# A change to a kernel

A Trainium2 kernel in Tile. Each change is traced through the code before it is run; then its result is given, and at the end why.

## The inputs

From the reference program:

~~~python
D_MODEL = 1024
BATCH = 1
SEQ = 256
DEPTH = 1
MEM_LEN = 256
GDN_HEADS = 4
GDN_DK = 128
GDN_DV = 128
GDN_CONV = 4
GDN_CHUNK = 64
SB_HEADS = 8
SB_DH = 64
SB_QBLOCK = 128
MEM_HEADS = 4
MEM_DH = 128
N_BRANCHES = 3
N_EXPERTS = 32
TOP_K = 4
D_FF = D_MODEL
SWIGLU_LIMIT = 7.0
SWIGLU_ALPHA = 1.702
MOE_BLOCK = 128
LN_EPS = 1e-5
NORM_EPS = 1e-6
DEEPNORM_ALPHA = (2 * DEPTH) ** 0.25
DEEPNORM_BETA = (8 * DEPTH) ** -0.25
GDN_QK = GDN_HEADS * GDN_DK
GDN_V = GDN_HEADS * GDN_DV
SB_W = SB_HEADS * SB_DH
MEM_W = MEM_HEADS * MEM_DH
GDN_CONV_CH = 2 * GDN_QK + GDN_V
IN_SIZES = (GDN_QK, GDN_QK, GDN_V, GDN_V, GDN_HEADS, GDN_HEADS, SB_W, SB_W, SB_W, MEM_W, N_BRANCHES * D_MODEL)
D_IN = sum(IN_SIZES)
kernel_name = 'hybrid_gdn_stickbreak_memxattn_moe_deepnorm'
_drawn_inputs = setup_inputs
def setup_inputs(seed: int = 0) -> dict:
    key = jax.random.key(seed)
    ks = jax.random.split(key, 24)
    f32 = jnp.float32
    nrm = lambda k, shape, scale: jax.random.normal(k, shape, f32) * scale
    dt = jnp.exp(jax.random.uniform(ks[5], (DEPTH, GDN_HEADS), f32, np.log(1e-3), np.log(1e-1)))
    return {
        'x': nrm(ks[0], (BATCH, SEQ, D_MODEL), 1.0),
        'mem': nrm(ks[1], (BATCH, MEM_LEN, D_MODEL), 1.0),
        'w_in': nrm(ks[2], (DEPTH, D_MODEL, D_IN), D_MODEL ** -0.5),
        'w_conv': nrm(ks[3], (DEPTH, GDN_CONV, GDN_CONV_CH), GDN_CONV ** -0.5),
        'a_log': jnp.log(jax.random.uniform(ks[4], (DEPTH, GDN_HEADS), f32, 1.0, 16.0)),
        'dt_bias': dt + jnp.log(-jnp.expm1(-dt)),
        'gdn_norm_w': 1.0 + nrm(ks[6], (DEPTH, GDN_DV), 0.01),
        'w_mem_kv': nrm(ks[7], (DEPTH, D_MODEL, 2 * MEM_W), D_MODEL ** -0.5),
        'w_p_gdn': nrm(ks[8], (DEPTH, GDN_V, D_MODEL), GDN_V ** -0.5),
        'w_p_sb': nrm(ks[9], (DEPTH, SB_W, D_MODEL), SB_W ** -0.5),
        'w_p_mem': nrm(ks[10], (DEPTH, MEM_W, D_MODEL), MEM_W ** -0.5),
        'w_o': nrm(ks[11], (DEPTH, D_MODEL, D_MODEL), D_MODEL ** -0.5 * DEEPNORM_BETA),
        'ln1_g': 1.0 + nrm(ks[12], (DEPTH, D_MODEL), 0.01),
        'ln1_b': nrm(ks[13], (DEPTH, D_MODEL), 0.01),
        'w_router': nrm(ks[14], (DEPTH, D_MODEL, N_EXPERTS), D_MODEL ** -0.5),
        'b_router': nrm(ks[15], (DEPTH, N_EXPERTS), 0.01),
        'w_gate_up': nrm(ks[16], (DEPTH, N_EXPERTS, D_MODEL, 2 * D_FF), D_MODEL ** -0.5),
        'b_gate_up': nrm(ks[17], (DEPTH, N_EXPERTS, 2 * D_FF), 0.01),
        'w_down': nrm(ks[18], (DEPTH, N_EXPERTS, D_FF, D_MODEL), D_FF ** -0.5 * DEEPNORM_BETA),
        'b_down': nrm(ks[19], (DEPTH, N_EXPERTS, D_MODEL), 0.01),
        'ln2_g': 1.0 + nrm(ks[20], (DEPTH, D_MODEL), 0.01),
        'ln2_b': nrm(ks[21], (DEPTH, D_MODEL), 0.01),
    }
def setup_inputs(seed=0):
    import zlib
    import numpy as np
    out = dict(_drawn_inputs(seed))
    spreads = {}
    factors = {'gdn_norm_w': 31.833,
     'ln1_g': 9.48,
     'ln1_b': 17.524,
     'b_router': 37.821,
     'b_gate_up': 21.418,
     'b_down': 41.865,
     'ln2_g': 200.0,
     'ln2_b': 191.577,
     'mem': 3.528,
     'w_mem_kv': 3.499,
     'w_p_mem': 3.706}
    for name, (base, spread) in spreads.items():
        noise = np.random.default_rng([zlib.crc32(name.encode()), seed]).standard_normal(out[name].shape)
        drawn = base * np.exp(spread * noise) if base else spread * noise
        out[name] = jnp.asarray(drawn.astype(out[name].dtype))
    for name, factor in factors.items():
        out[name] = (out[name] * factor).astype(out[name].dtype)
    return out
~~~

## The kernel

This version passes the check below. Parts that the changes do not touch are left out, as marked.

~~~python
import math
from contextlib import ExitStack
import concourse.bass as bass
import concourse.tile as tile
from concourse import mybir
from concourse._compat import with_exitstack
F32 = mybir.dt.float32
F32R = mybir.dt.float32r
I32 = mybir.dt.int32
U32 = mybir.dt.uint32
AF = mybir.ActivationFunctionType
OP = mybir.AluOpType
AX = mybir.AxisListType
PSUM = bass.MemoryType.PSUM
P = 128
T = 256
D = 1024
KT = D // P
NE = 32
CAP = 64
NRAW, NHL, NA, NB, XB, IFAT, LPP, Y1, Y2, Y3, SG, MG = 3, 3, 4, 3, 1, 13, 1, 3, 3, 3, 4, 2
# ... lines 22 to 26 left out
def tile_layer(ctx, tc, x, xT, memT, w_in, w_convT, a_log, dt_bias, gdn_norm_w, w_mem_kv, w_p_gdn, w_p_sb,
# ... lines 28 to 34 left out
    const = ctx.enter_context(tc.tile_pool(name="const", bufs=1))
    mo = ctx.enter_context(tc.tile_pool(name="moec", bufs=1))
    smal = ctx.enter_context(tc.tile_pool(name="smal", bufs=2))
    wraw = ctx.enter_context(tc.tile_pool(name="wraw", bufs=1))
    def ctile(shape, name, dt=F32, pool=const, tag=None, padded=None):
        return pool.tile(shape, dt, name=name, tag=tag or name, padded_shape=padded)
    V = {}
# ... lines 42 to 57 left out
    lp = ctx.enter_context(tc.tile_pool(name="lp", bufs=1))
    whl = ctx.enter_context(tc.tile_pool(name="whl", bufs=1))
# ... lines 60 to 69 left out
    def turn(pool, tag, n, shape, name, dt=F32, **kw):
        i = used.get(tag, 0)
        used[tag] = i + 1
        return pool.tile(shape, dt, name=name, tag=f"{tag}{i % n}", **kw)
    class Piece:
        def __init__(self, src, name, by="c", load=True):
            _, self.k, self.c = src.shape
            self.name, self.by, self.parts = name, by, []
            raw = turn(wraw, "raw", NRAW, [P, 2048], name)
# ... lines 79 to 81 left out
        def split(self):
# ... lines 83 to 86 left out
            hl = turn(whl, "hl", NHL, [P, 2, k, c], f"{self.name}s{h}", F32R, padded_shape=[P, 2, k, 1024 // k])
            nc.scalar.copy(hl[:, 0], src)
            V["split"] = nc.vector.tensor_tensor(hl[:, 1], src, hl[:, 0].bitcast(F32), OP.subtract)
            self.parts.append(hl)
        def cols(self, k, c0, c1):
            if self.by == "k":
                hl, k = self.parts[k * 2 // self.k], k % (self.k // 2)
            elif self.by == "c":
# ... lines 95 to 101 left out
    def split_to(src, hi, lo, name, nsplit, eng):
        raw = turn(wraw, "raw", NRAW, [P, 2048], name).rearrange("p (k c) -> p k c", c=T)
        st = KT // nsplit
        for q in range(nsplit):
            ks = slice(q * st, (q + 1) * st)
            eng.dma_start(raw[:, ks], src[:, ks])
            nc.scalar.copy(hi[:, ks], raw[:, ks])
            nc.vector.tensor_tensor(lo[:, ks], raw[:, ks], hi[:, ks].bitcast(F32), OP.subtract)
    def split_ps(ps, hi, lo):
        nc.scalar.copy(hi, ps)
        nc.vector.tensor_tensor(lo, ps, hi.bitcast(F32), OP.subtract)
    xh = ctile([P, KT, T], "xh", F32R, pool=lp)
    xl = ctile([P, KT, T], "xl", F32R, pool=lp)
    X = (xh, xl)
    def first_pieces(wsrc):
        xr = turn(wraw, "raw", NRAW, [P, KT, T], "xT")
        w = Piece(wsrc[:, :, 0:256], "wq0", load=False)
        hl = [turn(whl, "hl", NHL, [P, 2, KT, P], f"wq0s{h}", F32R) for h in range(2)]
        w.parts = hl
        xsrc = kview(xT)
        for q in range(4):
            ks = slice(2 * q, 2 * q + 2)
            nc.sync.dma_start(xr[:, ks], xsrc[:, ks])
            nc.sync.dma_start(w.raw[:, ks], wsrc[:, ks])
            for raw, hi, lo in ((xr[:, ks], xh[:, ks], xl[:, ks]),
                                (w.raw[:, ks, 0:P], hl[0][:, 0, ks], hl[0][:, 1, ks]),
                                (w.raw[:, ks, P:2 * P], hl[1][:, 0, ks], hl[1][:, 1, ks])):
                order(nc.scalar.copy(hi, raw), phase["load"])
                nc.vector.tensor_tensor(lo, raw, hi.bitcast(F32), OP.subtract)
# ... lines 131 to 143 left out
    ident = sel_mask("ident", [([[-1, P]], 0, 1, OP.is_equal)], const)
# ... lines 145 to 173 left out
    nc.gpsimd.tensor_tensor(ring[64], blk64, m32, OP.subtract)
    nc.gpsimd.tensor_tensor(m32, m32, m16, OP.subtract)
    nc.gpsimd.tensor_tensor(m16, m16, m8, OP.subtract)
    ring[32], ring[16] = m32, m16
    def chunks(name, full):
        m = ctile([P, 64], name, pool=ac)
        nc.gpsimd.tensor_tensor(m, full[:, 0:64], full[:, 64:P], OP.add)
        return m
    identc = chunks("identc", ident)
    trc = chunks("trc", triu64)
    stri64 = ctile([P, 64], "stri64", pool=ac)
    nc.gpsimd.tensor_tensor(stri64, trc, identc, OP.subtract)
    mneg = ctile([P, 64], "mneg", pool=ac)
    nc.gpsimd.tensor_scalar(mneg, trc, -NEG, NEG, op0=OP.mult, op1=OP.add)
# ... lines 188 to 212 left out
    def proj_T(xs, evac, name, n=KT, nm=2):
# ... lines 214 to 222 left out
    def proj_tok(xs, name, pc):
        def run(w):
# ... lines 225 to 227 left out
            for i in range(2):
                tsl = slice(i * P, (i + 1) * P)
                yield from acc3(ps[:, i * T:(i + 1) * T], lambda k: (xs[0][:, k, tsl], xs[1][:, k, tsl]),
                                lambda k: w.cols(k, 0, 256), KT)
            nc.scalar.copy(V[name][:, :, 256 * pc:256 * pc + 256], ps.rearrange("p (i c) -> p i c", i=2))
        return run
    def evac_to(dst, pc):
        def f(g, ps):
            nc.scalar.copy(dst[:, 2 * pc:2 * pc + 2, :].rearrange("p a b -> p (a b)"), ps)
        return f
    def z_evac(pc):
        def f(g, ps):
            if pc == 0:
                V["z"] = ctile([P, 4, T], "z", pool=wk, tag="sv")
            evac_to(V["z"], pc)(g, ps)
        return f
    def conv_evac(b, pc, cs, name):
        def evac(g, ps):
            for j in range(2):
# ... lines 247 to 250 left out
                nc.scalar.activation(dst, src, AF.Copy, scale=wcv[:, ct, 3:4])
                for sh in (1, 2, 3):
                    nc.vector.scalar_tensor_tensor(dst[:, sh:], src[:, :T - sh], wcv[:, ct, 3 - sh:4 - sh],
                                                   dst[:, sh:], op0=OP.mult, op1=OP.add)
# ... lines 255 to 266 left out
    ysb = ctile([P, 2, 4, T], "ysb", F32R, pool=lp)
# ... lines 268 to 270 left out
    def ab_piece(w):
        ps = psl("ps_ab")
        yield from acc3(ps[:, :T], lambda k: w.cols(k, 0, P), lambda k: (xh[:, k, :], xl[:, k, :]), KT)
        V["gabT"] = tmp.tile([P, T], F32, name="gabT", tag="t2", padded_shape=[P, 2 * T])
        nc.vector.tensor_copy(V["gabT"][0:8, :], ps[0:8, :T])
    def ab_post():
        yield
        ps = psl("ps_abt")
        for i in range(2):
            nc.tensor.transpose(ps[:, i * 8:(i + 1) * 8], V["gabT"][0:8, i * P:(i + 1) * P], ident[0:8, 0:8])
        ab3 = ps[:, :16].rearrange("p (i c) -> p i c", i=2)
        act(beta, ab3[:, :, 4:8], AF.Sigmoid)
        nc.vector.tensor_tensor(ga, ab3[:, :, 0:4], dtb[:, None, :].to_broadcast([P, 2, 4]), OP.add)
        yield
    CH = (slice(0, 64), slice(64, 128))
    def bc8(m):
        return m[:, None, :].to_broadcast([P, 8, 64])
    def gdn_chain():
# ... lines 289 to 292 left out
        act(spa, spa, AF.Ln, bias=one_c)
        nc.vector.tensor_scalar(spb, ga, 0.0, None, op0=OP.max)
        nc.vector.tensor_tensor(spa, spa, spb, OP.add)
        act(alog, alog, AF.Exp)
        gdec = ctile([P, 2, 4], "gdec", pool=wk)
        nc.vector.scalar_tensor_tensor(gdec, spa, -1.0, alog[:, None, :].to_broadcast([P, 2, 4]),
# ... lines 299 to 315 left out
        nc.vector.tensor_tensor(ekd, gcl[:, :, 4:8], ngc, OP.add)
# ... lines 317 to 322 left out
        for i in range(2):
            ps = psl(f"ps_gcb{i}")
            p3 = ps.rearrange("p (h t) -> p h t", h=4)
            for h in range(4):
                nc.tensor.matmul(p3[:, h, :], gdec[:, i, h:h + 1].to_broadcast([P, P]), triu64, start=True, stop=True)
            act(egb[:, i], p3, AF.Exp)
            for rows in CH:
                nc.vector.tensor_tensor(decT[rows, 4 * i:4 * i + 4, :], p3[rows, :, rows],
                                        mneg[rows, None, :].to_broadcast([64, 4, 64]), OP.add)
            yield
        nc.vector.tensor_tensor(decT, decT, ngc.rearrange("p i h -> p (i h)")[:, :, None].to_broadcast([P, 8, 64]), OP.add)
        act(decT, decT, AF.Exp)
        ps = psl("ps_bb")
        p3 = ps.rearrange("p (g t) -> p g t", g=8)
        for g in range(8):
            for rows in CH:
                nc.tensor.matmul(p3[rows, g, :], beta[rows, g // 4, g % 4:g % 4 + 1].to_broadcast([64, 64]),
                                 identc[rows, :], start=True, stop=True)
# ... lines 341 to 343 left out
        for src, kq, nm in ((ck, 0, "k"), (cq, 1, "q")):
            for hp in range(2):
# ... lines 346 to 353 left out
                act(rsf, ps, AF.Ln, bias=eps6)
                if kq:
                    act(rsf, rsf, AF.Exp, scale=-0.5, bias=lnq)
                else:
                    act(rsf, rsf, AF.Exp, scale=-0.5)
# ... lines 359 to 367 left out
        for i in range(2):
            ps = psl(f"ps_kt{i}")
            p3 = ps.rearrange("p (h t) -> p h t", h=4)
            for h in range(4):
                nc.tensor.transpose(p3[:, h, :], KQ[:, i, h, 0, :], ident)
            for h in range(4):
                nc.scalar.activation(Kp[:, i, h, :], p3[:, h, :], AF.Copy, scale=bege[:, i, h:h + 1])
# ... lines 375 to 378 left out
            for h in range(4):
                nc.tensor.transpose(p3[:, h, :], cv[:, h, i * P:(i + 1) * P], ident)
# ... lines 381 to 383 left out
        for i in range(2):
# ... lines 385 to 387 left out
            for h in range(4):
                for rows in CH:
                    nc.tensor.matmul(p4[rows, h], KQ[:, i, h, 0, rows], KQ[:, i, h, :, rows], start=True, stop=True)
            gs = slice(4 * i, 4 * i + 4)
            for rows in CH:
                nc.vector.tensor_tensor(B[rows, i, :, rows], p4[rows, :, 0, :], dbT[rows, gs, :], OP.mult)
            nc.vector.tensor_tensor(atT[:, gs, :], p4[:, :, 1, :], decT[:, gs, :], OP.mult)
# ... lines 395 to 400 left out
        def bc4(m):
            return m[:, None, :].to_broadcast([P, 4, P])
        YB = ctile([P, 2, 4, P], "YB", pool=wk1, tag="ck")
        A_ = ctile([P, 2, 4, P], "A", pool=wk1, tag="cq")
        def solve_steps(i):
            def t4(tag):
                return sv_pool.tile([P, 4, P], F32, name=f"{tag}{i}", tag=tag)
            def turned(dst, src, name):
                ps = psl(name)
                p3 = ps.rearrange("p (h t) -> p h t", h=4)
                for h in range(4):
                    nc.tensor.transpose(p3[:, h, :], src[:, h, :], ident)
                nc.scalar.copy(dst, p3)
                return dst
            A = turned(A_[:, i], B[:, i], f"ps_A{i}")
            NB, NA = t4("nB"), t4("nA")
# ... lines 417 to 419 left out
            nc.gpsimd.tensor_tensor(Y, bc4(ident), NB, OP.subtract)
            yield
            N2B, N2A = t4("n2B"), t4("n2A")
            nc.scalar.copy(N2B, mm4(f"pN2B{i}", NA, NB))
# ... lines 424 to 426 left out
            nc.scalar.copy(N4A, mm4(f"pN4A{i}", N2B, N2A))
            Yn = t4("y1")
            nc.vector.tensor_tensor(Yn, Y, mm4(f"pX{i}", N2A, Y), OP.add)
# ... lines 430 to 432 left out
            nc.vector.tensor_tensor(Yn, Y, mm4(f"pY{i}", N4A, Y), OP.add)
            Y = Yn
            yield
            for size, tg in ((16, "y1"), (32, "y0"), (64, "")):
# ... lines 437 to 439 left out
                G = t4("n2A")
                nc.scalar.copy(G, mm4(f"pG{size}{i}", UA, Y))
                yield
                Yn = t4(tg) if tg else YB[:, i]
                nc.vector.tensor_tensor(Yn, Y, mm4(f"pY{size}{i}", YA, G), OP.subtract)
# ... lines 445 to 450 left out
        for i in range(2):
            nc.scalar.copy(u[:, i], mm4(f"pu{i}", YB[:, i], Vp[:, i]))
# ... lines 453 to 456 left out
        for n in range(4):
            yield
            i, r0 = n // 2, 64 * (n % 2)
            rows = slice(r0, r0 + 64)
            if n == 0:
                vn = u[:, 0]
            else:
                ps = psl(f"ps_v{n}")
                p3 = ps.rearrange("p (h t) -> p h t", h=4)
                for h in range(4):
                    nc.tensor.matmul(p3[rows, h, :], wT[:, i, h, rows], S[:, h, :], start=True, stop=True)
                vn = sbp.tile([P, 4, P], F32, name=f"vn{n}", tag="rec", bufs=3)
                nc.vector.tensor_tensor(vn[rows], u[rows, i], p3[rows], OP.subtract)
# ... lines 470 to 472 left out
            for h in range(4):
                if n:
                    nc.tensor.matmul(p3[:, h, :], S[:, h, :], qg[:, i, h, rows], start=True, stop=False)
                nc.tensor.matmul(p3[:, h, :], vn[rows, h, :], atT[rows, 4 * i + h, :], start=(n == 0), stop=True)
            nc.scalar.copy(oT[:, :, n * 64:(n + 1) * 64], p3)
            if n < 3:
                ps = psl(f"ps_s{n}")
                p3 = ps.rearrange("p (h t) -> p h t", h=4)
                for h in range(4):
                    nc.tensor.matmul(p3[:, h, :], kd[rows, i, h, :], vn[rows, h, :], start=True, stop=True)
# ... lines 483 to 485 left out
                else:
                    for h in range(4):
                        nc.vector.scalar_tensor_tensor(S2[:, h, :], S[:, h, :], egb[:, i, h, r0 + 63:r0 + 64],
                                                       p3[:, h, :], op0=OP.mult, op1=OP.add)
# ... lines 490 to 492 left out
        for hp in range(2):
# ... lines 494 to 501 left out
            act(rsf, ps, AF.Ln, scale=1.0 / 128, bias=eps6)
            act(rsf, rsf, AF.Exp, scale=-0.5)
            nc.vector.scalar_tensor_tensor(o2, o2, nw, rs, op0=OP.mult, op1=OP.mult)
    def sb_pair(hp):
# ... lines 506 to 508 left out
        for s0, t0, zc in ((0, 0, slice(0, T)), (P, P, slice(T, T + P))):
            for j in range(2):
                nc.tensor.matmul(pz[j][:, zc], skT[CH[j], hp, s0:s0 + P], sqT[CH[j], hp, t0:T], start=True, stop=True)
        for j in range(2):
            nc.scalar.activation(z[:, j, :], pz[j][:, :384], AF.Copy, scale=isc)
# ... lines 514 to 516 left out
        act(e, e, AF.Ln, bias=one_c)
        sp = e
        nc.vector.scalar_tensor_tensor(sp, z, 0.0, e, op0=OP.max, op1=OP.add)
        sb = stri[:, None, :].to_broadcast([P, 2, P])
# ... lines 521 to 524 left out
        nc.scalar.copy(hi, sp)
        nc.vector.tensor_tensor(lo, sp, hi.bitcast(F32), OP.subtract)
        w = z
        for _ in range(Y1):
# ... lines 529 to 531 left out
        for n, v in enumerate((hi, lo)):
            nc.tensor.matmul(p3, trilo, v[:, :, 0:T], start=(n == 0), stop=False)
        for n, v in enumerate((hi, lo)):
            nc.tensor.matmul(p3[:, :, P:T], ones_r, v[:, :, T:T + P], start=False, stop=(n == 1))
        nc.vector.tensor_tensor(w[:, :, 0:T], z[:, :, 0:T], p3, OP.subtract)
        ps1 = psl(f"ps_i1{hp}")
        p3 = ps1[:, :T].rearrange("p (j t) -> p j t", j=2)
        for n, v in enumerate((hi, lo)):
            nc.tensor.matmul(p3, trilo, v[:, :, T:T + P], start=(n == 0), stop=(n == 1))
        nc.vector.tensor_tensor(w[:, :, T:T + P], z[:, :, T:T + P], p3, OP.subtract)
# ... lines 542 to 546 left out
        for _ in range(Y2):
            yield
        py = psl(f"ps_y{hp}")
        for s_, t0, wc in ((0, 0, slice(0, T)), (1, P, slice(T, T + P))):
# ... lines 551 to 556 left out
    def staggered(gens, depth, gap):
        gens, live, wait = list(gens), [], 0
        while gens or live:
            if gens and len(live) < depth and wait <= 0:
                live.append(gens.pop(0))
# ... lines 562 to 570 left out
        yield from staggered([sb_pair(hp) for hp in range(4)], 2, SG)
        V["sb"] = True
    msc = 128 ** -0.5
    def mem_head(h):
        ps = psl(f"ps_ms{h}")
# ... lines 576 to 579 left out
        nc.vector.tensor_reduce(mx, p3, AX.X, OP.max)
# ... lines 581 to 583 left out
        for i in range(2):
            act(pe[:, i, :], p3[:, i, :], AF.Exp, scale=msc, bias=mx[:, i:i + 1],
# ... lines 586 to 589 left out
        for _ in range(Y3):
# ... lines 591 to 593 left out
        for i in range(2):
            for m in range(2):
                nc.tensor.transpose(pt3[:, m, i * P:(i + 1) * P], pe[:, i, m * P:(m + 1) * P], ident)
        pT = sbz.tile([P, 2, T], F32, name=f"pT{h}", tag="spl", bufs=1, padded_shape=[P, 2, 768])
        nc.scalar.copy(pT, pt3)
# ... lines 599 to 601 left out
        py = psl(f"ps_my{h}")
# ... lines 603 to 609 left out
        yield from staggered([mem_head(h) for h in range(4)], 2, MG)
    mh = ctile([P, KT, T], "mh", F32R, pool=lp)
    ml = ctile([P, KT, T], "ml", F32R, pool=lp)
    def gdn_out():
        oT = V["oT"]
        yg = ctile([P, 2, 4, T], "yg", F32R, pool=lp, tag="mq")
        for hp in range(2):
            sg = tmp2(f"sgz{hp}")
            hs = slice(2 * hp, 2 * hp + 2)
# ... lines 619 to 623 left out
        V["mixT"] = ctile([P, KT, T], "mixT", pool=lp, tag="mix")
        dump("oT", oT)
    gts = {}
    def gate_tile(key):
        n = 4 * key[0] + 2 * key[1] + key[2]
        if n in (6, 7):
            if n == 6:
                V["gx"] = V["ew"].tile([P, 2, 2, T], F32, name="gate6", tag="xg", bufs=XB)
            return V["gx"][:, n - 6]
        tag, bufs = {4: ("el", 2), 5: ("el", 2), 10: ("el", 2), 11: ("el", 2)}.get(n, ("e3", 3))
        return V["ew"].tile([P, 2, T], F32, name=f"gate{n}", tag=tag, bufs=bufs)
# ... lines 635 to 639 left out
    def wp_run(b, hb):
        def evac(half, ps):
            mixT = V["mixT"]
            d0 = 4 * hb + 2 * half
            ds_ = slice(d0, d0 + 2)
            p3 = ps.rearrange("p (a t) -> p a t", a=2)
            g2 = gts[b, hb, half]
            if b == 0:
                nc.vector.tensor_tensor(mixT[:, ds_, :], p3, g2, OP.mult)
            else:
                nc.vector.tensor_tensor(g2, p3, g2, OP.mult)
                (nc.vector if b == 2 else nc.gpsimd).tensor_tensor(mixT[:, ds_, :], mixT[:, ds_, :], g2, OP.add)
            if b == 2:
                if "mx" not in V:
                    V["mx"] = [ctile([P, KT, T], nm, F32R, pool=lp, tag=tg) for nm, tg in (("mxh", "mq"), ("mxl", "ysb"))]
                split_ps(mixT[:, ds_, :], V["mx"][0][:, ds_, :], V["mx"][1][:, ds_, :])
        def run(w):
            yield from proj_T(V[f"y{b}"], evac, f"p{b}{hb}", n=4, nm=4)(w)
        return run
    l1T = ctile([P, 2, KT], "l1T", pool=mo)
    gW = ctile([P, KT, NE], "gW", pool=mo)
    c1 = ctile([P, NE], "c1", pool=mo)
    c0 = ctile([P, NE], "c0", pool=mo)
# ... lines 663 to 675 stand in the diff
        order(nc.vector.tensor_reduce(gbs[:, 0, :], gW.rearrange("p k e -> p e k"), AX.X, OP.add), V["split"])
        order(nc.vector.tensor_reduce(gbs[:, 1, :], bW.rearrange("p k e -> p e k"), AX.X, OP.add), V["split"])
        for _ in range(4):
            yield
        ps_c = psl("ps_c01")
        nc.tensor.matmul(ps_c[:, 0:2 * NE], ones, gbs.rearrange("p a e -> p (a e)"), start=True, stop=True)
        nc.scalar.copy(c1, ps_c[:, 0:NE])
        nc.vector.tensor_tensor(c0, ps_c[:, NE:2 * NE], brt, OP.add)
        yield
    mhalf = ccol(-0.5, "mhalf", pool=mo)
    iot = ctile([P, P], "iot", pool=mo)
    nc.gpsimd.iota(iot.rearrange("p (a b) -> p a b", a=2), pattern=[[0, 2], [1, 64]], base=1, channel_multiplier=0,
                   allow_small_or_imprecise_dtypes=True)
    if cap < 64:
        nc.gpsimd.memset(iot[:, cap:64], 1e6)
        nc.gpsimd.memset(iot[:, 64 + cap:128], 1e6)
    ioe = ctile([P, NE], "ioe", pool=mo)
    nc.gpsimd.iota(ioe, pattern=[[1, NE]], base=0, channel_multiplier=0, allow_small_or_imprecise_dtypes=True)
    G = ctile([P, 2, NE], "G", pool=mo)
    sel = ctile([P, 2, NE], "sel", pool=mo)
    rank = ctile([P, 2, NE], "rank", pool=mo)
    slots = {}
    cnt = [0]
# ... lines 699 to 709 left out
    def up_piece(e, k, reg=None):
        gu = w_gate_up[e:e + 1] if reg is None else w_gate_up[bass.ds(reg, 1)]
        return etile(gu[:, k * P:(k + 1) * P, :].rearrange("a p c -> p a c"), f"wu{e}_{k}")
    def down_piece(e, k, reg=None):
        dn = w_down[e:e + 1] if reg is None else w_down[bass.ds(reg, 1)]
        return etile(dn[:, k * 2 * P:(k + 1) * 2 * P, :].rearrange("o (a p) c -> p (o a) c", p=P), f"wd{e}_{k}",
                     2 if (e, k) == (nexp - 1, 3) else 1)
    WU, WD = {}, {}
    plan = []
    for e in range(nexp + 1):
        if e < nexp:
            plan += [(WU, up_piece, e, k) for k in range(KT)]
        if e > 0:
            plan += [(WD, down_piece, e - 1, k) for k in range(4)]
    def load_next():
        dst, fn, e, k = plan.pop(0)
        dst.setdefault(e, []).append(fn(e, k))
    def end_gdn():
        gdn.close()
        V["x1p"] = ctx.enter_context(tc.tile_pool(name="x1p", bufs=1, side="right"))
        wA = ctx.enter_context(tc.tile_pool(name="wA", bufs=1, side="right", reuse_waits="tile"))
        V["x1"] = ctile([P, 2, D], "x1", pool=V["x1p"])
        nc.gpsimd.dma_start(V["x1"], x.rearrange("(i p) d -> p i d", p=P))
# ... lines 733 to 735 left out
        def f():
            chains.append(chain())
# ... lines 738 to 748 left out
    def piece(src, name, run, before=None, after=None, **kw):
        pieces.append((src, name, run, before, after, kw))
    def in_cols(c0, n=256):
        return kview(w_in)[:, :, c0:c0 + n]
    for b, (nm, cs) in enumerate((("q", cq), ("k", ck), ("v", cv))):
        for pc in range(2):
            piece(in_cols(512 * b + 256 * pc), f"w{nm}{pc}", proj_T(X, conv_evac(b, pc, cs, nm), f"{nm}{pc}"),
# ... lines 756 to 759 left out
        yield from gdn_chain()
        end_gdn()
    piece(in_cols(2048, P), "wab", ab_piece, by="all", after=start(gdn_and_end))
    for nm, cc, dst in (("sq", 2056, sqT), ("sk", 2568, skT)):
        for pc in range(2):
            piece(in_cols(cc + 256 * pc), f"w{nm}{pc}", proj_T(X, evac_to(dst, pc), f"{nm}{pc}"))
    for pc in range(2):
        piece(in_cols(3080 + 256 * pc), f"wsv{pc}", proj_tok(X, "sv", pc), by="k", after=start(sb_chain) if pc else None)
    for pc in range(2):
        piece(in_cols(3592 + 256 * pc), f"wmq{pc}", proj_T(X, evac_to(mqT, pc), f"mq{pc}"),
              before=(lambda: split_to(kview(memT), mh, ml, "memT", 1, nc.sync)) if pc == 0 else None)
    for pc in range(2):
        piece(kview(w_mem_kv)[:, :, 256 * pc:256 * pc + 256], f"wmk{pc}",
              proj_T((mh, ml), evac_to(mkT, pc), f"mk{pc}"), after=start(mem_chain) if pc else None)
    for pc in range(2):
        piece(kview(w_mem_kv)[:, :, 512 + 256 * pc:768 + 256 * pc], f"wmv{pc}", proj_tok((mh, ml), "mv", pc),
              by="k", after=(lambda: V.update(mv_done=True)) if pc else None)
    def begin_gates():
        drain()
        table("sigmoid_and_others")
        gdn_out()
        attn.close()
        V["mo2"] = mo2 = ctx.enter_context(tc.tile_pool(name="mo2", bufs=1, reuse_waits="tile"))
# ... lines 783 to 796 stand in the diff
    for pc in range(2):
        piece(in_cols(1536 + 256 * pc), f"wz{pc}", proj_T(X, z_evac(pc), f"z{pc}"), after=begin_gates if pc else None)
    def gate_pieces(b, hb):
        for pc in range(2):
            piece(in_cols(4104 + 1024 * b + 512 * hb + 256 * pc), f"wg{b}{hb}{pc}",
                  proj_T(X, gate_evac((b, hb, pc)), f"g{b}{hb}{pc}"))
    def branch_piece(b, hb, **kw):
        piece(kview((w_p_gdn, w_p_sb, w_p_mem)[b])[:, :, 512 * hb:512 * hb + 512], f"wp{b}{hb}", wp_run(b, hb), **kw)
    for hb in range(2):
        gate_pieces(0, hb)
        branch_piece(0, hb)
    gate_pieces(1, 0)
    gate_pieces(1, 1)
    gate_pieces(2, 0)
    branch_piece(1, 0)
    gate_pieces(2, 1)
    pieces[-1] = pieces[-1][:4] + (lambda: free("xh", "xl"),) + pieces[-1][5:]
    branch_piece(1, 1)
    branch_piece(2, 0)
    branch_piece(2, 1, after=lambda: open_tail())
    def fetch(i):
        if i >= len(pieces):
# ... lines 819 to 821 left out
        src, name, run, before, after, kw = pieces[i]
        if before:
            before()
        w = Piece(src, name, **kw)
# ... lines 826 to 829 left out
    lg = ctile([P, 2, NE], "lg", pool=mo)
    mx8 = ctile([P, 2, 8], "mx8", pool=mo)
    ix8 = ctile([P, 2, 8], "ix8", U32, pool=mo)
    bst = ctile([P, 2, 4, 6], "bst", pool=mo)
    def ln_finish(bs, i, name):
        mv = smal.tile([P, 2], F32, name=f"mv{name}{i}", tag="mv")
        nc.vector.bn_aggr(mv, bs)
        rs = smal.tile([P, 3], F32, name=f"rs{name}{i}", tag="rsl")
        nc.vector.tensor_scalar(rs[:, 0:1], mv[:, 1:2], 1e-5, None, op0=OP.add)
# ... lines 839 to 842 left out
    def open_tail():
        dump("mixT", V["mixT"])
        table("natural_log_exp_and_others")
        V["rT"] = [V["ew"].tile([P, 2, T], F32, name=f"rT{pc}", tag=("e3", "e3", "e3", "el")[pc],
                                bufs=(3, 3, 3, 2)[pc]) for pc in range(4)]
        free("sq", "mix")
    def some_expert_loads(n):
        for _ in range(n):
# ... lines 851 to 854 left out
    def out_transpose(i, pc):
        x1 = V["x1"]
        tsl = slice(i * P, (i + 1) * P)
        pt = psl(f"ps_xt{i}{pc}")
        p3 = pt[:, :T].rearrange("p (k t) -> p k t", k=2)
        for k in range(2):
            nc.tensor.transpose(p3[:, k, :], x1[:, i, (2 * pc + k) * P:(2 * pc + k + 1) * P], ident)
        nc.scalar.copy(V["rT"][pc][:, :, tsl], p3)
        rmm.append((i, pc))
    def logits_mm(i, pc):
        if pc == 0:
            psr[i] = psm.tile([P, 512], F32, name=f"ps_r{i}", tag=f"r{i}", bufs=1)
        for k in (2 * pc, 2 * pc + 1):
            nc.tensor.matmul(psr[i][:, :NE], V["rT"][pc][:, k % 2, i * P:(i + 1) * P], gW[:, k, :], start=(k == 0),
                             stop=(k == KT - 1))
    def out_piece(pc):
        def run(w):
            x1 = V["x1"]
            for i in range(2):
                tsl = slice(i * P, (i + 1) * P)
                ps = pmm(f"ps_wo{i}{pc}")[:, :T]
                half = 0
                for _ in acc3(ps, lambda k: (V["mx"][0][:, k, tsl], V["mx"][1][:, k, tsl]), lambda k: w.cols(k, 0, T), KT):
                    yield
                    if half == 0:
                        while rmm:
                            logits_mm(*rmm.pop(0))
                        while trans:
                            out_transpose(*trans.pop(0))
                    half += 1
                v = x1[:, i, T * pc:T * (pc + 1)]
                nc.vector.scalar_tensor_tensor(v, v, ALPHA, ps, op0=OP.mult, op1=OP.add)
# ... lines 887 to 892 left out
    def router():
        while trans:
            while rmm:
                logits_mm(*rmm.pop(0))
            out_transpose(*trans.pop(0))
        nmr[0] = ln_finish(bst[:, 0], 0, "a")
        nmr[1] = ln_finish(bst[:, 1], 1, "a")
        while rmm:
            logits_mm(*rmm.pop(0))
        for i in range(2):
            l = lg[:, i, :]
            nc.vector.scalar_tensor_tensor(l, c1, nmr[i][0], psr[i][:, :NE], op0=OP.mult, op1=OP.add)
            nc.vector.scalar_tensor_tensor(l, l, nmr[i][1], c0, op0=OP.mult, op1=OP.add)
            nc.vector.max(mx8[:, i, :], l)
            nc.vector.max_index(ix8[:, i, :], mx8[:, i, :], l)
            oh4 = smal.tile([P, 4, NE], F32, name=f"oh{i}", tag="oh")
            nc.vector.tensor_tensor(oh4, ioe[:, None, :].to_broadcast([P, 4, NE]),
                                    ix8[:, i, 0:4, None].to_broadcast([P, 4, NE]), OP.is_equal)
            nc.vector.tensor_reduce(sel[:, i, :], oh4.rearrange("p k e -> p e k"), AX.X, OP.add)
    def gates_of():
        for i in range(2):
            nm = smal.tile([P, 1], F32, name=f"nm{i}", tag="nm")
            nc.gpsimd.tensor_scalar(nm, mx8[:, i, 0:1], -1.0, None, op0=OP.mult)
            ex = smal.tile([P, NE], F32, name=f"ex{i}", tag="ex")
            act(ex, lg[:, i, :], AF.Exp, bias=nm)
            sm = smal.tile([P, 1], F32, name=f"gs{i}", tag="gs")
            nc.vector.scalar_tensor_tensor(G[:, i, :], ex, 1.0, sel[:, i, :], op0=OP.mult, op1=OP.mult, accum_out=sm)
            nc.vector.reciprocal(sm, sm)
            nc.vector.tensor_scalar(G[:, i, :], G[:, i, :], sm, None, op0=OP.mult)
    def x1_norm():
        x1 = V["x1"]
        for i in range(2):
            nm, rs = nmr[i]
            nb = smal.tile([P, 1], F32, name=f"nb{i}", tag="nb")
            nc.gpsimd.tensor_tensor(nb, nm, rs, OP.mult)
            for h in range(2):
                v = x1[:, i, 512 * h:512 * h + 512]
                nc.scalar.activation(v, v, AF.Identity, scale=rs, bias=nb)
    cur = fetch(0)
    for i, (src, name, run, before, after, kw) in enumerate(pieces):
        nxt = fetch(i + 1)
        for n, _ in enumerate(run(cur)):
            if nxt is not None and n == 1 and nxt.by != "all":
                nxt.split()
            step()
# ... lines 938 to 944 stand in the diff
    nc.tensor.matmul(ps[:, NE:2 * NE], stri, sel[:, 1, :], start=True, stop=False)
    nc.tensor.matmul(ps[:, NE:2 * NE], ones, sel[:, 0, :], start=False, stop=True)
    p3 = ps[:, :2 * NE].rearrange("p (i e) -> p i e", i=2)
    nc.vector.scalar_tensor_tensor(rank, p3, 1.0, sel, op0=OP.add, op1=OP.mult)
    x1_norm()
    pmms.close()
    table("sigmoid_and_others")
    phase["load"] = None
    psy = ctx.enter_context(tc.tile_pool(name="psy", bufs=1, space=PSUM, reuse_waits="tile"))
# ... lines 954 to 960 stand in the diff
    def gather(e, rcol):
        g2 = ew.tile([P, 2, 2, 64], F32, name=f"g2_{e}", tag="g2")
        nc.vector.tensor_tensor(g2, iot[:, None, None, :64].to_broadcast([P, 2, 2, 64]),
                                rcol[:, :, :, None].to_broadcast([P, 2, 2, 64]), OP.is_equal)
        xg = ew.tile([P, KT, 2, 64], F32, name=f"xg_{e}", tag="xg", bufs=XB)
        XG[e] = xg[:, :, 0, :]
        if e != "o":
            XG[e + 1] = xg[:, :, 1, :]
        for q in range(2):
            ps = psg.tile([P, 4, P], F32, name=f"ps_xg{e}{q}", tag=("misc", "o")[q])
            for k in range(4):
                d = 4 * q + k
                for i in range(2):
                    nc.tensor.matmul(ps[:, k, :], x1[:, i, d * P:(d + 1) * P], g2[:, i].rearrange("p a b -> p (a b)"),
                                     start=(i == 0), stop=(i == 1))
            for k in range(4):
                d = 4 * q + k
                dst = xg[:, d].rearrange("p a b -> p (a b)")
                g, b = l1T[:, 0, d:d + 1], l1T[:, 1, d:d + 1]
                if k % 2 == 0:
# ... lines 981 to 996 stand in the diff
        nc.vector.tensor_scalar(g, pg, 7.0, None, op0=OP.min)
        nc.vector.tensor_scalar(l, pl, 7.0, -7.0, op0=OP.min, op1=OP.max)
        act(s, g, AF.Sigmoid, scale=1.702)
# ... lines 1000 to 1041 stand in the diff
                else:
# ... lines 1043 to 1066 stand in the diff
        ps = psg.tile([P, 512], F32, name="ps_mx", tag="misc")
        nc.tensor.transpose(ps[:1, :P], rmx, ident)
        rm1 = smal.tile([1, 1], F32, name="rm1", tag="rm1")
        nc.vector.tensor_reduce(rm1, ps[:1, :P], AX.X, OP.max)
        rmi = smal.tile([1, 1], I32, name="rmi", tag="rmi", bufs=1)
        nc.vector.tensor_copy(rmi, rm1)
        return rmi
    def further_slots():
        ring, c0 = slots["ring"], cnt[0]
        slots["ring"], cnt[0] = [ring[(c0 + j) % len(ring)] for j in range(8)], 0
        ecur = ctile([P, 1], "ecur", pool=mo2)
        nc.vector.memset(ecur, 0.0)
        rk = ctile([P, 2, NE], "rk", pool=mo2)
        nc.vector.tensor_scalar(rk, rank, -float(cap), None, op0=OP.add)
        i4 = ew.tile([P, 4, NE], F32, name="o_i4", tag="o_i4", bufs=1)
        nc.vector.tensor_tensor(i4, ident.rearrange("p (c e) -> p c e", e=NE), ioe[:, None, :].to_broadcast([P, 4, NE]),
# ... lines 1083 to 1088 stand in the diff
                nc.vector.tensor_scalar(oh, ioe, ecur, None, op0=OP.is_equal)
                here = ew.tile([P, 1], F32, name="o_he", tag="o_he", bufs=1)
                nc.vector.tensor_tensor(here, row, ecur, OP.is_equal)
                rc = ew.tile([P, 2], F32, name="o_rc", tag="o_rc", bufs=1)
                gc = ew.tile([P, 2], F32, name="o_gc", tag="o_gc", bufs=1)
                for src, dst in ((rk, rc), (G, gc)):
# ... lines 1095 to 1110 stand in the diff
        slots["ring"], cnt[0] = ring, c0
    for e in range(nexp + 1):
        load(e)
        if e == IFAT:
            load(e + 1)
# ... lines 1116 to 1122 stand in the diff
            residual(e - 5)
# ... lines 1124 to 1135 stand in the diff
        for h in range(2):
            nc.vector.bn_stats(bs[:, h, :], yps[i][h])
        nm, rs = ln_finish(bs, i, "b")
        nb = smal.tile([P, 1], F32, name=f"nbo{i}", tag="nb")
        V["nb"] = nc.vector.tensor_tensor(nb, nm, rs, OP.mult)
        fin.append((nm, rs, nb))
    for i in range(2):
        nm, rs, nb = fin[i]
        for h in range(2):
            hs = slice(512 * h, 512 * h + 512)
            v = x1[:, i, hs]
            if i == h:
                nc.scalar.activation(v, yps[i][h], AF.Identity, scale=rs, bias=nb)
                eng = nc.gpsimd if i == 0 else nc.vector
                order(eng.tensor_tensor(v, v, ln2[:, 0, hs], OP.mult), V["pow"] if i == 0 else V["nb"])
                eng.tensor_tensor(v, v, ln2[:, 1, hs], OP.add)
            else:
                order(nc.vector.scalar_tensor_tensor(v, yps[i][h], nm, ln2[:, 0, hs], op0=OP.add, op1=OP.mult), V["nb"])
                nc.vector.scalar_tensor_tensor(v, v, rs, ln2[:, 1, hs], op0=OP.mult, op1=OP.add)
            nc.sync.dma_start(out[i * P:(i + 1) * P, hs], v)
NAMES = ("x", "xT", "memT", "w_in", "w_convT", "a_log", "dt_bias", "gdn_norm_w", "w_mem_kv", "w_p_gdn", "w_p_sb",
         "w_p_mem", "w_o", "ln1_g", "ln1_b", "ln1_T", "w_router", "b_router", "w_gate_up", "b_gate_up", "w_down",
         "b_down", "ln2_g", "ln2_b")
def layout(inputs):
# ... lines 1160 to 1164 left out
    a["ln1_T"] = np.ascontiguousarray(np.stack([a["ln1_g"], a["ln1_b"]]).reshape(2, KT, P).transpose(2, 0, 1))
# ... lines 1166 to 1179 left out
~~~

## The check

Each version is built for the chip and then run in the instruction-level simulator with its race detector on. The run must end, and the outputs must be finite and agree with the reference within bounds. A version can fail by a data race, a semaphore race, a deadlock, NaN or inf, wrong values, a read of memory that it has not written, or a refusal by the build. The simulator fills memory that was never written with NaN and refuses most reads of bytes that still belong to an earlier tile. Tile gives a tile its slot at its first write; tiles of one tag take their slots in the order in which the code first writes them, while other ready work may be reordered; a deadlock over slots is found when the kernel is built. The race detector takes semaphore waits and drains, with what follows from them, as order. Queue order serves between TensorE's matmuls and transposes, except in the row-tile case below; on another engine it does not order a compute instruction's write after an earlier compute instruction's read, whatever the distance. It also counts as data races, when nothing orders them, two engines on one PSUM bank and 32-partition quadrant, reads included; two matmuls from different row tiles of one tiling mode into one bank and quadrant; and two Pool instructions in which different Q7 cores both read or both write the same 16 partitions, the cores being counted from each operand's start partition. A wait on an engine's compute instruction covers its earlier compute instructions. Most reads of SBUF or PSUM bytes last written under another tensor's name are refused, padding included.

## Change 1, to the kernel above

~~~diff
--- before.py
+++ after.py
@@ -663,13 +663,18 @@
     def router_consts():
         ew = V["ew"]
         wr = ew.tile([P, KT, NE], F32, name="wr", tag="g2")
-        bW = ew.tile([P, KT, NE], F32, name="bW", tag="gg")
+        bW = ew.tile([P, KT, NE], F32, name="bW", tag="g2")
         gbs = ew.tile([P, 2, NE], F32, name="gbs", tag="o_pr", bufs=1)
         brt = ew.tile([P, NE], F32, name="brt", tag="o_oh", bufs=1)
         nc.gpsimd.dma_start(wr, w_router.rearrange("(k p) e -> p k e", p=P))
         nc.gpsimd.dma_start(brt, bcast_rows(b_router))
         nc.gpsimd.dma_start(l1T, ln1_T)
-        for _ in range(12):
+        for _ in range(8):
+            yield
+        bias, braw = V["bias"], V["braw"]
+        nc.scalar.copy(bias, braw)
+        nc.vector.tensor_tensor(bias[64:P], braw[64:P], bias[64:P].bitcast(F32), OP.subtract)
+        for _ in range(4):
             yield
         nc.gpsimd.tensor_tensor(gW, wr, l1T[:, 0, :, None].to_broadcast([P, KT, NE]), OP.mult)
         nc.gpsimd.tensor_tensor(bW, wr, l1T[:, 1, :, None].to_broadcast([P, KT, NE]), OP.mult)
@@ -783,14 +788,19 @@
         V["ew"] = ctx.enter_context(tc.tile_pool(name="ew", bufs=2, reuse_waits="tile"))
         wB = ctx.enter_context(tc.tile_pool(name="wB", bufs=1, reuse_waits="tile"))
         slots["ring"] += [(wB, f"w{i}") for i in range(NB)] + [(lp, "mh"), (lp, "ml")]
-        V["bgu"] = bgu = ctile([P, 512], "bgu", pool=mo2)
-        V["brow"] = brow = ctile([P, 512], "brow", pool=mo2)
-        for c in range(4):
-            nc.gpsimd.dma_start(bgu[32 * c:32 * c + 32, :], b_gate_up[:, 512 * c:512 * c + 512])
-        for h in range(2):
-            nc.gpsimd.dma_start(brow[32 * h:32 * h + 32, :], b_down[:, 512 * h:512 * h + 512])
+        V["lnr"] = lnr = ctile([32, P], "lnr", pool=mo2)
         for n, v in enumerate((ln1_g, ln1_b, ln2_g, ln2_b)):
-            nc.gpsimd.dma_start(brow[64 + 2 * n:66 + 2 * n, :], v.rearrange("(h c) -> h c", h=2))
+            nc.gpsimd.dma_start(lnr[8 * n:8 * n + 8, :], v.rearrange("(q c) -> q c", q=8))
+        V["braw"] = turn(wraw, "raw", NRAW, [P, 2048], "braw")[:, :1536].rearrange("p (t c) -> p t c", t=3)
+        for r in range(4):
+            rows, c = slice(32 * r, 32 * r + 32), r % 2
+            nc.gpsimd.dma_start(V["braw"][rows, 0:2, :],
+                                b_gate_up.rearrange("e (t c f) -> c e t f", t=2, c=2)[c])
+            nc.gpsimd.dma_start(V["braw"][rows, 2, :], b_down[:, 512 * c:512 * c + 512])
+        V["bias"] = ctile([P, 3, 512], "bias", F32R, pool=mo2)
+        V["brs"] = brs = ctile([P, NE, 2], "brs", pool=mo2)
+        for c in range(2):
+            nc.gpsimd.tensor_tensor(brs[:, :, c], ident[:, 32 * c:32 * c + 32], ident[:, 64 + 32 * c:96 + 32 * c], OP.add)
         chains.append(router_consts())
     def free(*tags):
         slots["ring"] += [(lp, t) for t in tags]
@@ -938,7 +948,7 @@
         if after:
             after()
         cur = nxt
-    x1, bgu, brow, mo2, ew = [V[n] for n in ("x1", "bgu", "brow", "mo2", "ew")]
+    x1, bias, brs, lnr, mo2, ew = [V[n] for n in ("x1", "bias", "brs", "lnr", "mo2", "ew")]
     router()
     ps = psl("ps_rk")
     nc.tensor.matmul(ps[:, 0:NE], stri, sel[:, 0, :], start=True, stop=True)
@@ -954,7 +964,7 @@
     psg = ctx.enter_context(tc.tile_pool(name="psg", bufs=1, space=PSUM, reuse_waits="tile"))
     slots["ring"] += [(wraw, f"raw{i}") for i in range(NRAW)] + [(whl, f"hl{i}") for i in range(NHL)] + [(lp, "mq"), (lp, "ysb")]
     yps = [[psy.tile([P, 512], F32, name=f"y{i}{dh}", tag=f"y{i}{dh}") for dh in range(2)] for i in range(2)]
-    XG, ACT, GC = {}, {}, {}
+    XG, ACT, SEL, YO = {}, {}, {}, {}
     def load(e):
         while plan and plan[0][2] <= e - (plan[0][0] is WD):
             load_next()
@@ -981,16 +991,18 @@
                     nc.scalar.activation(dst, ps[:, k, :], AF.Identity, scale=g, bias=b)
                 else:
                     nc.vector.tensor_scalar(dst, ps[:, k, :], g, b, op0=OP.mult, op1=OP.add)
-    def gemm1(e, bias, rc, gc):
+    def gemm1(e, sel, between=None):
         pg = psg.tile([P, 512], F32, name=f"pg{e}", tag="glu")
         pl = psg.tile([P, 512], F32, name=f"pl{e}", tag="lin")
+        for t, ps in enumerate((pg, pl)):
+            nc.tensor.matmul(ps, sel, bias[:, t, :], start=True, stop=False)
         outs = [(pg, 0), (pg, 1), (pl, 0), (pl, 1)]
-        for c, (ps, h) in enumerate(outs):
-            nc.tensor.matmul(ps[64 * h:64 * h + 64, :], *bias(c), start=True, stop=False)
         for k in range(KT):
             for c, (ps, h) in enumerate(outs):
                 nc.tensor.matmul(ps[64 * h:64 * h + 64, :], XG[e][:, k, :], WU[e][k][:, 512 * c:512 * c + 512],
                                  start=False, stop=(k == KT - 1))
+            if k == 0 and between:
+                between()
         g = ew.tile([P, 512], F32, name=f"eg{e}", tag="e3", bufs=3)
         s = ew.tile([P, 512], F32, name=f"es{e}", tag="e3", bufs=3)
         l = ew.tile([P, 512], F32, name=f"el{e}", tag="el")
@@ -1000,42 +1012,48 @@
         nc.vector.scalar_tensor_tensor(l, l, 1.0, g, op0=OP.add, op1=OP.mult)
         nc.vector.tensor_tensor(l, l, s, OP.mult)
         ACT[e] = l
-        GC[e] = (rc, gc)
-    def gemm2(e, bias):
-        rc, gc = GC[e]
-        gg = ew.tile([P, 2, P], F32, name=f"gg{e}", tag="gg")
-        for i in range(2):
-            nc.vector.tensor_scalar(gg[:, i, :], iot, rc[i], gc[i], op0=OP.is_equal, op1=OP.mult)
+    def gemm2(e, sel, rc, gates):
         pt = psg.tile([P, 4, P], F32, name=f"pt{e}", tag="misc")
         for j in range(4):
             nc.tensor.transpose(pt[:, j, :], ACT[e][:, j * P:(j + 1) * P], ident)
         aT = ew.tile([P, 4, 2, 64], F32, name=f"aT{e}", tag="e3", bufs=3)
         nc.scalar.copy(aT.rearrange("p j a b -> p j (a b)"), pt)
-        pq = psg.tile([P, 4, P], F32, name=f"pq{e}", tag="misc")
-        for i in range(2):
-            nc.tensor.transpose(pq[:, i, :], gg[:, i, :], ident)
-        gT = ew.tile([P, 2, P], F32, name=f"gT{e}", tag="gT", bufs=1)
-        nc.vector.tensor_copy(gT, pq[:, :2, :])
+        pq = psg.tile([P, 512], F32, name=f"pq{e}", tag="misc")
+        gg = ctile([P, 2, P], f"gg{e}", pool=mo, tag="gW")
+        nc.vector.tensor_tensor(gg, iot[:, None, :].to_broadcast([P, 2, P]), rc[:, :, None].to_broadcast([P, 2, P]),
+                                OP.is_equal)
+        for i in range(2):
+            nc.tensor.transpose(pq[:, i * P:(i + 1) * P], gg[:, i, :], ident)
+        for i in range(2):
+            nc.tensor.matmul(pq[:, T:T + 1], gg[:, i, :], gates[i], start=(i == 0), stop=(i == 1), skip_group_check=True)
         po = psg.tile([P, 512], F32, name=f"po{e}", tag="o")
-        for h in range(2):
-            nc.tensor.matmul(po[64 * h:64 * h + 64, :], *bias(h), start=True, stop=False)
+        nc.tensor.matmul(po, sel, bias[:, 2, :], start=True, stop=False)
+        gT = ew.tile([P, 2, P], F32R, name=f"gT{e}", tag="gT", bufs=1)
+        nc.vector.tensor_copy(gT.rearrange("p i t -> p (i t)"), pq[:, :T])
+        gs = ew.tile([P, 1], F32, name=f"gs{e}", tag="gs")
+        nc.vector.tensor_copy(gs, pq[:, T:T + 1])
         for ft in range(8):
             for h in range(2):
                 nc.tensor.matmul(po[64 * h:64 * h + 64, :], aT[:, ft % 4, ft // 4, :],
                                  WD[e][ft // 2].rearrange("p (a c) -> p a c", a=2)[:, ft % 2, 512 * h:512 * h + 512],
                                  start=False, stop=(ft == 7))
-        o = ew.tile([P, 512], F32, name=f"eo{e}", tag="e3", bufs=3)
-        nc.scalar.copy(o, po)
-        for i in range(2):
-            for h in range(2):
-                nc.tensor.matmul(yps[i][h], gT[64 * h:64 * h + 64, i, :], o[64 * h:64 * h + 64, :], start=(e == 0),
-                                 stop=(e == nexp - 1), skip_group_check=True)
+        oh = ew.tile([P, 512], F32R, name=f"oh{e}", tag="e3", bufs=3)
+        ol = ew.tile([P, 512], F32R, name=f"ol{e}", tag="e3", bufs=3)
+        nc.scalar.activation(oh, po, AF.Copy, scale=gs)
+        nc.vector.scalar_tensor_tensor(ol, po, gs, oh.bitcast(F32), op0=OP.mult, op1=OP.subtract)
+        YO[e] = (gT, oh, ol)
+    def scatter(e):
+        gT, oh, ol = YO.pop(e)
+        for n, o in enumerate((oh, ol)):
+            for i in range(2):
+                for h in range(2):
+                    nc.tensor.matmul(yps[i][h], gT[64 * h:64 * h + 64, i, :], o[64 * h:64 * h + 64, :],
+                                     start=(e == 0 and n == 0), stop=(e == nexp - 1 and n == 1), skip_group_check=True)
     def residual(h):
         hs = slice(512 * h, 512 * h + 512)
         res = [ew.tile([P, 512], F32, name=f"res{i}{h}", tag="e3", bufs=3) for i in range(2)]
         for n in range(2):
-            ps = psg.tile([P, 512], F32, name=f"ps_ln{h}{n}", tag="misc")
-            nc.tensor.matmul(ps, *ln_row(n, h), start=True, stop=True)
+            ps = ln_row(n, h, f"ps_ln{h}{n}")
             for i in range(2):
                 if n == 0:
                     nc.vector.scalar_tensor_tensor(res[i], x1[:, i, hs], ALPHA, ps, op0=OP.mult, op1=OP.mult)
@@ -1043,24 +1061,23 @@
                     nc.vector.scalar_tensor_tensor(res[i], ps, ALPHA, res[i], op0=OP.mult, op1=OP.add)
         for i in range(2):
             nc.tensor.matmul(yps[i][h], ident, res[i], start=False, stop=False, skip_group_check=True)
-    def ln_row(n, h):
-        r = 64 + 2 * n + h
-        return ident[64:72, r:r + 1].to_broadcast([8, P]), brow[64:72, :]
+    def ln_row(n, h, name):
+        ps = psg.tile([P, 512], F32, name=name, tag="misc")
+        for q in range(4):
+            r = 8 * n + 4 * h + q
+            nc.tensor.matmul(ps[:, q * P:(q + 1) * P], ident[0:32, r:r + 1].to_broadcast([32, P]), lnr, start=True,
+                             stop=True, skip_group_check=True)
+        return ps
     def ln2_rows():
         ln2 = wpool_tile("ln2").rearrange("p (n d) -> p n d", n=2)
         for h in range(2):
             for n in range(2):
-                ps = psg.tile([P, 512], F32, name=f"ps_l2{h}{n}", tag="misc")
-                nc.tensor.matmul(ps, *ln_row(2 + n, h), start=True, stop=True)
-                nc.scalar.copy(ln2[:, n, 512 * h:512 * h + 512], ps)
+                nc.scalar.copy(ln2[:, n, 512 * h:512 * h + 512], ln_row(2 + n, h, f"ps_l2{h}{n}"))
         return ln2
-    def rcol(e):
-        return [rank[:, i, e:e + 1] for i in range(2)]
-    def bias_rows(t, e):
-        def f(c):
-            r = slice(32 * c, 32 * c + 32)
-            return ident[r, 32 * c + e:32 * c + e + 1].to_broadcast([32, 64]), t[r, :]
-        return f
+    def spread(halves, name, pool=smal, tag="oh", **kw):
+        sel = pool.tile([P, P], F32R, name=name, tag=tag, **kw)
+        nc.gpsimd.tensor_copy(sel.rearrange("p (c s) -> p c s", c=2), halves[:, :, None].to_broadcast([P, 2, 64]))
+        return sel
     def largest_count():
         rmx = smal.tile([P, 1], F32, name="rmx", tag="rmx")
         nc.vector.tensor_reduce(rmx, rank.rearrange("p i e -> p (i e)"), AX.X, OP.max)
@@ -1083,6 +1100,8 @@
                                 OP.mult)
         row = ctile([P, 1], "orow", pool=mo2)
         nc.vector.tensor_reduce(row, i4, AX.XY, OP.add)
+        half = ctile([P, 2], "ohalf", pool=mo2)
+        nc.vector.tensor_reduce(half, brs.rearrange("p e c -> p c e"), AX.X, OP.add)
         with tc.For_i(0, -(-T // cap) - 1, 1):
             with tc.For_i(0, nexp, 1) as er:
                 oh = ew.tile([P, NE], F32, name="o_oh", tag="o_oh", bufs=1)
@@ -1095,16 +1114,15 @@
                     pr = ew.tile([P, 2, NE], F32, name="o_pr", tag="o_pr", bufs=1)
                     nc.vector.tensor_tensor(pr, src, oh[:, None, :].to_broadcast([P, 2, NE]), OP.mult)
                     nc.vector.tensor_reduce(dst, pr, AX.X, OP.add)
-                def bias(t):
-                    def f(c):
-                        r = slice(32 * c, 32 * c + 32)
-                        return here[r, 0:1].to_broadcast([32, 64]), t[r, :]
-                    return f
+                zo = ew.tile([P, 2], F32, name="o_zo", tag="o_zo", bufs=1)
+                nc.vector.tensor_scalar(zo, half, here, None, op0=OP.mult)
+                osel = spread(zo, "osel", ew, "o_i4", bufs=1)
                 WU["o"] = [up_piece("o", k, er) for k in range(KT)]
                 gather("o", rc[:, :, None].to_broadcast([P, 2, 2]))
-                gemm1("o", bias(bgu), [rc[:, i:i + 1] for i in range(2)], [gc[:, i:i + 1] for i in range(2)])
+                gemm1("o", osel)
                 WD["o"] = [down_piece("o", k, er) for k in range(4)]
-                gemm2("o", bias(brow))
+                gemm2("o", osel, rc, [gc[:, i:i + 1] for i in range(2)])
+                scatter("o")
                 nc.vector.tensor_scalar(ecur, ecur, 1.0, None, op0=OP.add)
             nc.vector.memset(ecur, 0.0)
             nc.vector.tensor_scalar(rk, rk, -float(cap), None, op0=OP.add)
@@ -1116,7 +1134,10 @@
         if e < nexp:
             if e % 2 == 0:
                 gather(e, rank[:, :, e:e + 2])
-            gemm1(e, bias_rows(bgu, e), rcol(e), [G[:, i, e:e + 1] for i in range(2)])
+            SEL[e] = spread(brs[:, e, :], f"sel{e}")
+            gemm1(e, SEL[e], (lambda: scatter(e - 2)) if e - 2 in YO else None)
+        elif e - 2 in YO:
+            scatter(e - 2)
         if e == 1:
             gates_of()
         if e in (5, 6):
@@ -1124,12 +1145,14 @@
         if e == nexp - 1:
             ln2 = ln2_rows()
         if e:
-            gemm2(e - 1, bias_rows(brow, e - 1))
+            gemm2(e - 1, SEL[e - 1], rank[:, :, e - 1], [G[:, i, e - 1:e] for i in range(2)])
         if e == 2:
             rmi = largest_count()
         if e == IFAT:
+            scatter(e - 1)
             with tc.If(nc.values_load(rmi[0:1, 0:1], min_val=0, max_val=T) > cap):
                 further_slots()
+    scatter(nexp - 1)
     fin = []
     for i in range(2):
         bs = smal.tile([P, 2, 6], F32, name=f"bsb{i}", tag="bs")
~~~

### Trace

**1. Hunks, in order.**
- `router_consts`: `bW` moves from tag "gg" to "g2". After 8 yields `bias` is built from `braw`, and 4 more yields follow.
- `begin_gates`: `bgu` and `brow` go. New are `lnr` [32,128], `braw` (a raw ring turn), `bias` [128,3,512] F32R and `brs` [128,32,2].
- Unpacking and dictionaries: `SEL` and `YO` replace `GC`.
- `gemm1`: two 128-row bias matmuls, and a `between` hook after k=0.
- `gemm2`: `gg` in mo tag "gW", `gs` from PSUM column 256, F32R `gT`, `oh`, `ol`.
- `scatter`: split out and delayed.
- `residual`, `ln_row`, `ln2_rows`: four matmuls into one misc tile.
- `spread` replaces `bias_rows`; `further_slots` gains `half`, `zo`, `osel`.
- Main loop: `scatter(e - 2)` in `gemm1(e)`, `scatter(12)` before the If, `scatter(31)` after the loop.

**2. Is every byte of `braw` and `bias` written before it is read?** For r=0..3, rows 32r..32r+31 get slots 0:2 and slot 2, with c = 0,1,0,1. The source `[c]` of "e (t c f) -> c e t f" is [32,2,512], matching `braw[rows, 0:2, :]`. Columns 0..1535 of all 128 rows are therefore filled. `nc.scalar.copy(bias, braw)` writes all of `bias`, then rows 64..127 become `braw - hi` at identical elements. Rows 0..63 hold hi and rows 64..127 hold lo, with row = 32c+e (+64). Both inputs of the subtraction start at partition 64, one quadrant.

**3. Can `braw` block the raw ring?** A later piece on the same tag waits for the release after the ACT copy and the DVE subtraction. Those depend only on the `braw` DMAs and on `bias`, not on any later piece. A piece traced before the 8th yield would merely wait. The body of `step` is not printed; yields in `router_consts` before the `gbs` reductions still total 12, as before. No cycle appears.

**4. Does `sel` pick the right rows?** `brs[p,e,c] = ident[p,32c+e] + ident[p,64+32c+e]`, so rows 32c+e and 64+32c+e are 1. `spread` gives sel[p, c*64+s] = brs[p,e,c]. For e=5, output row 64+s sums rows 37 and 101, which are hi and lo of expert 5, c=1. For t=0, c=1 that is gate columns 512..1023, and `(pg, 1)` adds `WU` columns 512:1024. t=1 gives columns 1024.., matching `pl`. Slot 2 gives the `b_down` halves for `po`. The values match the removed `bias_rows`.

**5. PSUM bits in `pg`, `pl`, `po`.** The bias matmul has start=True over all four quadrants and 512 columns. The Trainium skill's PSUM page says that clears the bank's bits and sets those of the columns written. The following start=False matmuls on 64-row halves therefore accumulate. All contract over K=128, so no separate row tiles meet.

**6. `pq`: does the gate column survive?** Two transposes write columns 0..255, then `gg.T @ gates` writes column 256 with start at i=0 and accumulation at i=1. The start clears bits but not data, and nothing accumulates into columns 0..255 afterwards. `iot` repeats 1..64 twice, so `gs[64h+s]` is the gate of slot s in both halves; an empty slot gives 0. (po·gs) scattered by a one-hot `gT` equals the old product. For "o", `rc` is [P,2] and `gc[:, i:i+1]` is [P,1]; for numbered experts `rank[:, :, e-1]` is [P,2]. `gates_of` runs at e=1 before `gemm2(0)`.

**7. Is "gW" free?** gW is [P,8,32], 1024 B, and gg is [P,2,128], 1024 B. gW's readers, the `gbs` reduction and `logits_mm`, are all traced before `gemm2(0)`. Each later `gg` waits on the transposes and gate matmuls of the previous one, which stand earlier.

**8. "e3" with 3 slots: can a first write wait on something later?**
- e=0: eg0, es0.
- e=1: eg1, es1, aT0, oh0, ol0.
- e=2: `scatter(0)` comes after k=0 of `gemm1(2)`, before eg2. eg2 may take aT0's slot, es2 oh0's; both releases are earlier.
- e=5: after `scatter(3)`, eg5 and es5; then res0 and res1 before aT4. The last reads of ol3 and of the activations precede those.
- In `gemm2`, aT, oh and ol fill exactly three slots.
- e=13: `scatter(11)`, `gemm2(12)`, `scatter(12)`, so the If enters with none live; each inner trip ends in `scatter("o")`. At e=14 12 is no longer in `YO`, so `between` is None.
- e=32: `scatter(30)`, `gemm2(31)`, then `scatter(31)`.

Every release stands before the wait for it.

**9. One-slot "gT" and two-slot "oh".** gT(e-1) is written in trip e after `scatter(e-2)`, and at 14 after `scatter(12)`. SEL[e] is written in trip e and needs SEL[e-2] released; its last use is `gemm2(e-2)` in trip e-1. SEL[e-1] and SEL[e] fill the two slots. Router `oh0`, `oh1` are read before e=0.

**10. Duplicate names.** `gs0`, `gs1`, `oh0` and `oh1` now name two tiles each. The passing kernel already draws `t4("y1")` twice for one i, plus `psy` tiles called `y10`; a repeated name is evidently not an identity.

**11. `yps`.** `start=(e == 0 and n == 0)` covers each of the four banks once; n=1 accumulates. `"o" == 0` is False. Bank [i][h] always receives row tile 64h, never both. The residual identity matmuls use K=128 and come at e=5 and e=6, after `scatter(0)` at e=2. Stop flags fall on e=31, n=1.

**12. `oh` and `ol`.** ACT and DVE both read `po`, but `ol` also reads `oh`, so DVE follows ACT. Scale and scalar are [P,1] in SBUF, and each instruction has one PSUM tensor input. Hi plus lo recovers the precision that one F32R operand would drop.

**13. `lnr` and `ln_row`.** Row r=8n+4h+q is 128 consecutive values; four q cover 512 columns. Each column block is a complete group, so later starts cost no data. Stationary [32,128] and moving [32,128] match.

**14. `further_slots`.** `row` is p mod 32, `half[p,c]` is 1 where p's 32-row group has parity c, so `zo` reproduces `brs` for expert `ecur`. `osel` is 512 B like `i4`, whose last reader precedes the loop.

**15. Legality and space.** `spread` and `brs` use Pool on SBUF only. `gT`, `oh`, `ol`, `bias` and `sel` all have writers with F32R outputs. The Trainium skill does not say whether an F32R matmul may sit at row 64. Space: mo2 gains 512+6144+256−4096 = 2816 B plus `half`; ew loses 2×1024 for "gg" and gains small columns. Net growth is about 0.9 KiB; the total cannot be formed.

**16. Forecast.** No fault was found. The riskiest new access is the delayed read of `oh`/`ol` under three "e3" slots around the If, closed by the `scatter(e - 1)` before it. What remains open is a build refusal over F32R operands or space. A pass is expected.

Verdict before the run: it passes the check (chance of passing: 80 in 100).

### Result

The version passed the check. It also gave the right result on a Trainium2 chip.

## Why change 1 passed

A near version deadlocked:

~~~text
DeadlockException: Deadlock detected!
Tile ego_5818 (needed by I-5686, BassTileConditionalBlock from kernel.py::1152) is waiting for a slot of tag 'e3' of pool 'ew' (bufs=3); only 2 of that tag's slots are held (by oh12_5668, ol12_5669), but this control-flow block can't start until as many are free as its body uses.
Tile wd14_1_6026 (needed by I-6027, InstDMACopy from kernel.py::713) is waiting for a slot of tag 'hl1' of pool 'whl' (bufs=1); all of that tag's slots are held by wu14_0_5554.
Tile wd14_2_6028 (needed by I-6029, InstDMACopy from kernel.py::713) is waiting for a slot of tag 'hl2' of pool 'whl' (bufs=1); all of that tag's slots are held by wu14_1_5556.
[cut]
~~~

From that version to this one:

~~~diff
--- before.py
+++ after.py
@@ -1075,6 +1075,6 @@
                 nc.scalar.copy(ln2[:, n, 512 * h:512 * h + 512], ln_row(2 + n, h, f"ps_l2{h}{n}"))
         return ln2
-    def spread(halves, name):
-        sel = smal.tile([P, P], F32R, name=name, tag="oh")
+    def spread(halves, name, pool=smal, tag="oh", **kw):
+        sel = pool.tile([P, P], F32R, name=name, tag=tag, **kw)
         nc.gpsimd.tensor_copy(sel.rearrange("p (c s) -> p c s", c=2), halves[:, :, None].to_broadcast([P, 2, 64]))
         return sel
@@ -1117,5 +1117,5 @@
                 zo = ew.tile([P, 2], F32, name="o_zo", tag="o_zo", bufs=1)
                 nc.vector.tensor_scalar(zo, half, here, None, op0=OP.mult)
-                osel = spread(zo, "osel")
+                osel = spread(zo, "osel", ew, "o_i4", bufs=1)
                 WU["o"] = [up_piece("o", k, er) for k in range(KT)]
                 gather("o", rc[:, :, None].to_broadcast([P, 2, 2]))
@@ -1136,6 +1136,6 @@
                 gather(e, rank[:, :, e:e + 2])
             SEL[e] = spread(brs[:, e, :], f"sel{e}")
-            gemm1(e, SEL[e], (lambda: scatter(e - 2)) if e > 1 else None)
-        else:
+            gemm1(e, SEL[e], (lambda: scatter(e - 2)) if e - 2 in YO else None)
+        elif e - 2 in YO:
             scatter(e - 2)
         if e == 1:
@@ -1150,4 +1150,5 @@
             rmi = largest_count()
         if e == IFAT:
+            scatter(e - 1)
             with tc.If(nc.values_load(rmi[0:1, 0:1], min_val=0, max_val=T) > cap):
                 further_slots()
~~~

The change splits `scatter` off from `gemm2` and delays it, so `oh` and `ol` stay live after `gemm2(e - 1)` and hold two of the three "e3" slots. The dangerous place is the conditional block at `if e == IFAT:`, with `IFAT` 13. Its body writes five "e3" tiles per trip (eg, es, aT, oh, ol for "o"), so it uses all three slots. The rule comes from the message: the "control-flow block can't start until as many are free as its body uses". No skill page is needed.

`scatter(e - 1)` ahead of the `tc.If` reads `oh12` and `ol12` there, and the block finds three slots. `e - 2 in YO` then keeps trip 14 from popping key 12 again.

The near version lacked that call. Expert 12's scatter stood in `gemm1(14)`, traced after the block: the block waited for oh12_5668 and ol12_5669, and their readers came behind the block. The message names this pair. The `wd14_1` and `wd14_2` waits are likely downstream, since `wu14_0` and `wu14_1` are read by `gemm1(14)`. Moving `osel` to "o_i4" seems likely not to be the cure: SEL[12] is last read in `gemm2(12)`, so one "oh" slot was free (that move alone: not run).

The trace in hindsight. The forecast was right. Step 8 decided it: `scatter(12)` runs before the If, "so the If enters with none live", and 12 is then gone from `YO`. It did not state the block-entry rule, but its count meets it.

Recounted: 512+6144+256−4096 is 2816 B; less 2048 B for "gg" and plus small padded columns this is near 0.9 KiB; rows 37 and 101 for expert 5 hold; the yields total 12.

Step 3 rested partly on the unprinted body of `step`, step 10 on an inference about names, step 15 on a space total that could not be formed. The pass settles all three for the build and the simulator. The chip run, right as well, also covers step 15's F32R operands at row 64.

To carry over. When a change delays the last reader of a tile past a `tc.If`, count the slots of that tag still held at the block's entry against those that its body uses; where too few are left free, tracing the delayed reader before the block, as here, is a cure.
